# A change to a kernel

A Trainium2 kernel in raw Bass. Each change is traced through the code before it is run; then its result is given, and at the end why.

## The inputs

From the reference program:

~~~python
D_MODEL = 1024
BATCH = 1
SEQ = 256
DEPTH = 1
HEAD_DIM = 64
SB_HEADS = 8
DIL_GROUPS = ((128, 1), (512, 4), (2048, 16))
DIL_HEADS_PER_GROUP = 4
N_DIL_GROUPS = len(DIL_GROUPS)
DIL_HEADS = DIL_HEADS_PER_GROUP * N_DIL_GROUPS
SB_WIDTH = SB_HEADS * HEAD_DIM
DIL_WIDTH = DIL_HEADS * HEAD_DIM
DIL_OUT_WIDTH = DIL_HEADS_PER_GROUP * HEAD_DIM
IN_COLS = 3 * SB_WIDTH + 3 * DIL_WIDTH + 2 * D_MODEL
Q_BLOCK = 128
ROPE_THETA = 10000.0
PEER_HEADS = 8
PEER_NKEYS = 128
PEER_EXPERTS = PEER_NKEYS * PEER_NKEYS
PEER_QDIM = 256
PEER_HALF = PEER_QDIM // 2
PEER_TOPK = 16
PEER_TOKEN_CHUNK = 128
N_MOD = 6
EPS = 1e-6
PLE_DIM = 256
SGU_CHUNK = 128
SGU_GROUPS = 8
SGU_WIDTH = D_MODEL
SGU_GROUP_DIM = SGU_WIDTH // SGU_GROUPS
ATT_HEADS = 16
ATT_WIDTH = ATT_HEADS * HEAD_DIM
MOBA_BLOCK = 256
MOBA_TOPK = 3
Q_CHUNK = 64
REL_BUCKETS = 32
REL_MAX_DIST = 1024
D_FF = 4 * D_MODEL
SPLITS = (SGU_WIDTH, SGU_WIDTH, ATT_WIDTH, ATT_WIDTH, ATT_WIDTH, D_MODEL, D_MODEL)
def setup_inputs(seed=0):
    out = dict(first_inputs(seed))
    for name, value in second_inputs(seed + 1).items():
        if name != "x":
            out[name + "_2"] = value
    return out
def setup_inputs(seed=0):
    import zlib
    import numpy as np
    out = dict(_drawn_inputs(seed))
    spreads = {}
    factors = {'b_ada': 5.446,
     'g_mix': 8.0,
     'g_ffn': 6.124,
     'ln_v_g_2': 4.943,
     'ln_v_b_2': 8.0,
     'norm_ple_g_2': 26.278}
    for name, (base, spread) in spreads.items():
        noise = np.random.default_rng([zlib.crc32(name.encode()), seed]).standard_normal(out[name].shape)
        drawn = base * np.exp(spread * noise) if base else spread * noise
        out[name] = __import__('jax').numpy.asarray(drawn.astype(out[name].dtype))
    for name, factor in factors.items():
        out[name] = (out[name] * factor).astype(out[name].dtype)
    return out
~~~

## The kernel

This version passes the check below. Parts that the changes do not touch are left out, as marked.

~~~python
from contextlib import ExitStack
import numpy as np
import concourse.bass as bass
from concourse import mybir
F32 = mybir.dt.float32
U32 = mybir.dt.uint32
ALU = mybir.AluOpType
ACT = mybir.ActivationFunctionType
AX = mybir.AxisListType
P = 128
T, D = 256, 1024
TT, KC = T // P, D // P
HD = 64
SBW, DILW = 512, 768
SB_PAIRS = SBW // P
# ... lines 16 to 19 left out
NU = TT * NH
DFF = 4096
AH = 16
NBUCK = 32
PLE = 256
EPS = 1e-6
SCALE = HD ** -0.5
GELU_A, GELU_C = 0.044715, float(np.sqrt(2.0 / np.pi))
NEG = -1e30
LOWEST = -3.0e38
# ... lines 30 to 40 stand in the diff
FIRST += [(s, c) for c in range(KC) for s in ("ga", "gb")]
FIRST += [("br0", c) for c in range(KC)]
FIRST += [("out0", c) for c in range(KC)]
FIRST += [("lsv", j) for j in range(SB_PAIRS)] + [("q0", half) for half in (0, 1)]
FIRST += [("ldv", j) for j in range(4)] + [("q1", half) for half in (0, 1)]
FIRST += [("lga", 0), ("lgb", 0)]
GROUPS = [("v0", 4), ("v1", 4), ("bq0", 4), ("bk0", 4), ("bq1", 4), ("bk1", 4), ("va0", 4), ("va1", 4), ("u0", 4), ("u1", 4),
          ("ga0", 4), ("ga1", 4), ("gb0", 4), ("gb1", 4), ("plp", 2), ("wo0", 4), ("wo1", 4)]
GROUPS += [(f"ff1{g}", 4) for g in range(8)] + [("ff20", 16), ("ff21", 16), ("ple0", 4), ("ple1", 4)]
WINDOW = {name: w for w, (name, _) in enumerate(GROUPS)}
# ... lines 51 to 66 left out
SHARED = len(FIRST)
for phase in range(-1, NH):
    u = phase + 3
    if phase in (3, 4):
        what = "br1" if phase == 3 else "out1"
        FIRST += [(what, c) for c in range(3)] + [(f"q{u}", 0), (what, 3), (f"q{u}", 1)] + [(what, c) for c in range(4, KC)]
    elif phase < 3:
        FIRST += late_gates(phase)[2 if phase < 0 else 0:2] + [(f"q{u}", 0), (f"q{u}", 1)] + late_gates(phase)[2:]
    else:
        FIRST += [(f"q{u}", 0), (f"q{u}", 1)]
TURNS = 0
for n in range(LEAD + QUARTERS):
    if n >= LEAD:
        FIRST.append(("w0", n - LEAD))
    if has_turn(n):
        if TURNS // TOPK + NH + 3 < NU and TURNS % TOPK in (5, 7):
            FIRST.append((f"q{TURNS // TOPK + NH + 3}", TURNS % TOPK // 7))
        TURNS += 1
assert TURNS == NH * TOPK
ALONE = len(FIRST)
FIRST += [("w1", n) for n in range(QUARTERS)]
KEPT = {("q8", half): ("q7", half) for half in (0, 1)}
SLOT, BEFORE = {}, {}
loads, held = [0] * RING, [None] * RING
order = list(range(RING))
for n, name in enumerate(FIRST):
    if n == SHARED:
        order = list(range(VR, RING))
    elif n == ALONE:
        order += list(range(VR))
# ... lines 97 to 109 left out
LAST = ((("ple0", 0, 512), ("ple1", 512, 1024)), (("ple0", 0, 512), ("ple1", 512, 768), ("ple1b", 768, 1024)))
# ... lines 111 to 113 left out
    def tick(self):
        self.n += 1
        return self.sem
# ... lines 117 to 123 left out
def build(nc, A, K, out):
    with ExitStack() as ctx:
        def sb(name, shape, dt=F32):
            return ctx.enter_context(nc.sbuf_tensor(name, shape, dt))
        def sem(name):
            return ctx.enter_context(nc.semaphore(name))
        ident = sb("ident", [P, P])
        ones = sb("ones", [P, P])
        eps_cols = sb("eps", [P, 2])
        eps, eps4 = eps_cols[:, 0:1], eps_cols[:, 1:2]
        xT = sb("xT", [P, KC, T])
        hT = sb("hT", [P, KC, T])
        tmp = sb("tmp", [P, KC, T])
        merged = sb("merged", [P, KC, T])
        roots = sb("roots", [P, 2, T])
        rt, rstd = roots[:, 0, :], roots[:, 1, :]
# ... lines 140 to 143 left out
        col = {n: vecT[:, KC * i:KC * (i + 1)] for i, n in enumerate(VECTORS)}
# ... lines 145 to 147 left out
        mod = [modT[:, KC * i:KC * (i + 1)] for i in range(6)]
        gain = sb("gain", [P, 2, KC])
# ... lines 150 to 168 left out
        qs, ks = carve(SB_PAIRS, T), carve(SB_PAIRS, T)
# ... lines 170 to 192 left out
        ada_sum = carve(3, 512)
# ... lines 194 to 252 left out
        ps = {b: None for b in BANKS}
        for b in ("M0", "M1", "SA"):
            ps[b] = ctx.enter_context(nc.psum_tensor(f"ps_{b}", [P, 512], F32))[:, :]
# ... lines 256 to 258 left out
        ps["T0"], ps["T1"] = twin[:, 0:512], twin[:, 512:1024]
        ps["OT"] = ctx.enter_context(nc.psum_tensor("ps_OT", [P, 512], F32))[:, :]
        done = {b: sem(f"done_{b}") for b in BANKS}
        free = {b: sem(f"free_{b}") for b in BANKS}
        claims = {b: 0 for b in BANKS}
        use = {}
# ... lines 265 to 268 left out
        ada_in = [sem(f"ada_in{s}") for s in range(4)]
        ada_used, ada_ready, mod_ready = sem("ada_used"), sem("ada_ready"), sem("mod_ready")
        setup_done, silu_half, silu_ready = sem("setup_done"), sem("silu_half"), sem("silu_ready")
        sq_ready = sem("sq_ready")
        scaled, h_norm1, h_norm2 = sem("scaled"), sem("h_norm1"), sem("h_norm2")
# ... lines 274 to 298 left out
        def last_tanh(lo, hi):
            return z2 if hi <= 512 else sq2[:, lo - 512:hi - 512]
# ... lines 301 to 307 left out
        def produced(name):
            bank, n = use[name]
            return done[bank], n + 1
        def emptied(name):
            bank, n = use[name]
            return free[bank], n + 1
        def released(name):
            return free[use[name][0]]
# ... lines 316 to 318 left out
        def tile_tok(t):
            return slice(t * P, (t + 1) * P)
        @block.tensor
        def _(pe):
            mm = nc.tensor.matmul
            projections = [0]
            def claim(bank, name):
                n = claims[bank]
                claims[bank] += 1
                use[name] = (bank, n)
                if n > 0:
                    pe.wait_ge(free[bank], n)
                return ps[bank]
            def claim_m(name):
                projections[0] += 1
                return claim(f"M{(projections[0] + 1) % 2}", name)
            def finish(m, name):
                m.then_inc(done[use[name][0]], 1)
            def tile(name):
# ... lines 338 to 351 stand in the diff
                    tile(t)
                lo, n = SLOT[tiles[0]][0], len(tiles)
                for c in range(KC):
                    m = mm(bank[:, 0:n * P], hT[:, c, tile_tok(tt)], ring[:, lo:lo + n, c, :],
# ... lines 356 to 371 stand in the diff
                return slice(HD * (hh % 2), HD * (hh % 2) + HD)
            def stick_scores0():
                for j in range(SB_PAIRS):
                    pe.wait_ge(*emptied(("sq", j)))
                    pe.wait_ge(*emptied(("sk", j)))
                banks = claim("SA", ("score0", 0)), claim("S0", ("score0", 1))
                for j in range(SB_PAIRS):
                    for g in range(2):
                        r = head_rows(g)
                        m = mm(banks[g][:, j * P:(j + 1) * P], ks[r, j, 0:P], qs[r, j, 0:P], start=True, stop=True)
                        if j == SB_PAIRS - 1:
                            finish(m, ("score0", g))
            def stick_sums0(g):
                bank = claim(f"T{g}", ("sums0", g))
                pe.wait_ge(stick_sp, g + 1)
                finish(mm(bank, tri, sp[:, g, :], start=True, stop=True), ("sums0", g))
            def stick_out0():
                bank = claim("OT", "stick0")
                pe.wait_ge(*emptied(("sv", 0)))
                for g in range(2):
                    r = head_rows(g)
                    pe.wait_ge(stick_p, g + 1)
                    for j in range(SB_PAIRS):
                        h = 2 * j + g
                        m = mm(bank[r, j * P:(j + 1) * P], vs[:, 0, h * HD:(h + 1) * HD], ez[:, g, j * P:(j + 1) * P],
                               start=True, stop=True)
                finish(m, "stick0")
            def stick_scores1(g):
                r = head_rows(g)
                for b, keys, name in (("S0", 0, "score1k0"), ("S1", 1, "score1k1")):
                    bank = claim(b, (name, g))
                    for j in range(SB_PAIRS):
                        m = mm(bank[:, j * P:(j + 1) * P], ks[r, j, tile_tok(keys)], qs[r, j, P:T], start=True, stop=True)
                    finish(m, (name, g))
            def stick_sums1(g):
                old, new = claim("SA", ("sums1k0", g)), claim("S1", ("sums1k1", g))
                pe.wait_ge(stick_sp, 2 + g + 1)
                mm(old, tri, sp[:, 0, :], start=True, stop=False)
                finish(mm(old, ones[:, :], sp[:, 1, :], start=False, stop=True), ("sums1k0", g))
                finish(mm(new, tri, sp[:, 1, :], start=True, stop=True), ("sums1k1", g))
            def stick_out1(g):
                bank = claim("OT", ("stick1", g))
# ... lines 414 to 416 left out
                for j in range(SB_PAIRS):
                    h = 2 * j + g
                    for keys in range(2):
                        m = mm(bank[r, j * P:(j + 1) * P], vs[:, keys, h * HD:(h + 1) * HD],
                               ez[:, keys, j * P:(j + 1) * P], start=keys == 0, stop=keys == 1)
                finish(m, ("stick1", g))
            def rotate(x):
                for s, kind in enumerate(("dq", "dk")):
                    bank = claim(f"T{s}", ("rot", x, s))
                    pe.wait_ge(*emptied((kind, x)))
                    finish(mm(bank[:, 0:T], rot, raw[:, x % 2, s, :], start=True, stop=True), ("rot", x, s))
            def pair(i, g):
                return DIL_G * i + g
            def dil_scores0(i, h):
                bank = claim(("SA", "S0")[h], ("dil0", i, h))
                pe.wait_ge(roped_ready, pair(i, DIL_G - 1) + 1)
                r = head_rows(h)
                for g in range(DIL_G):
                    x = pair(i, g)
                    m = mm(bank[:, g * P:(g + 1) * P], roped[r, x, 0, 0:P], roped[r, x, 1, 0:P], start=True, stop=True)
                finish(m, ("dil0", i, h))
            def dil_turn0(i, h):
                bank = claim(f"T{h}", ("turn0", i, h))
# ... lines 440 to 442 left out
                finish(m, ("turn0", i, h))
            def dil_out0(i):
                bank = claim("OT", ("dilo0", i))
# ... lines 446 to 503 left out
            def out1(t, k):
                bank = claim_m((f"out{t}", k))
                w = tile((f"out{t}", k))
                for c in range(KC):
                    if k == 0:
                        pe.wait_ge(merged_tile, KC * t + c + 1)
                    m = mm(bank[:, 0:P], w[:, c, :], tile_merged[:, c, :], start=c == 0, stop=c == KC - 1)
                finish(m, (f"out{t}", k))
            def tile_norm(bank, name, nth):
                b = claim(bank, name)
                for c in range(KC):
                    pe.wait_ge(sq_ready, KC * nth + c + 1)
                    m = mm(b[:, 0:P], ones[:, :], squares[:, c, :], start=c == 0, stop=c == KC - 1)
                finish(m, name)
            def norm_part(c):
                pe.wait_ge(sq_ready, KC + c + 1)
                m = mm(ps["SA"][:, 0:P], ones[:, :], squares[:, c, :], start=c == 0, stop=c == KC - 1)
                if c == KC - 1:
                    finish(m, ("norm2", 0))
            def turn_rows(t, half, b):
                bank = claim(b, ("rows", t, half))
                for n in range(4):
                    c = 4 * half + n
                    pe.wait_ge(h_norm2, KC * t + c + 1)
                    m = nc.tensor.transpose(bank[:, n * P:(n + 1) * P], hT[:, c, tile_tok(t)], ident[:, :])
                finish(m, ("rows", t, half))
            def query(u, half):
                t, h = divmod(u, NH)
                name = (f"q{u}", half)
                bank = claim_m(name) if u < NH + 3 else claim("SA", name)
                w = tile(name)
                for c in range(KC):
                    if u in (0, NH) and half == 0:
                        pe.wait_ge(h_norm2, KC * t + c + 1)
                    m = mm(bank[:, 0:P], w[:, c, :], hT[:, c, tile_tok(t)], start=c == 0, stop=c == KC - 1)
                finish(m, (f"q{u}", half))
            def scores(u):
                bank = claim("OT", ("sub", u))
                for half in range(2):
                    pe.wait_ge(*emptied((f"q{u}", half)))
                    m = mm(bank[:, half * NK:(half + 1) * NK], qT[:, 2 * (u % 2) + half, :],
                           keysT[:, 2 * head_of(u) + half, :], start=True, stop=True)
                finish(m, ("sub", u))
            def half_scores(half):
                name = ("sub", 0, half)
                bank = claim(("OT", "T0")[half], name)
                pe.wait_ge(*emptied(("q0", half)))
                finish(mm(bank[:, 0:NK], qT[:, half, :], keysT[:, half, :], start=True, stop=True), name)
            def accumulate(u, k):
# ... lines 553 to 558 left out
                if first:
                    claim("T0", ("y", t, 0))
                    claim("T1", ("y", t, 1))
                pe.wait_ge(diag_ready, i + 1)
                pe.wait_ge(v_in[n % VR], 16 * (n // VR + 1))
                low = mm(twin[:, 0:512], dg[:, i % 8, :], v_ring[n % VR][:, 0:512], start=first, stop=last)
                high = mm(twin[:, 512:1024], dg[:, i % 8, :], v_ring[n % VR][:, 512:1024], start=first, stop=last)
                if last:
                    finish(low, ("y", t, 0))
                    finish(high, ("y", t, 1))
# ... lines 569 to 572 left out
            def turn_x(t, half):
                bank = claim(("S0", "S1")[half], ("xrows", t, half))
                for n in range(4):
                    c = 4 * half + n
                    pe.wait_ge(x_out1, KC * t + c + 1)
                    m = nc.tensor.transpose(bank[:, n * P:(n + 1) * P], xT[:, c, tile_tok(t)], ident[:, :])
                finish(m, ("xrows", t, half))
            def spread_gt2(half):
                bank = claim(("S0", "S1")[half], ("gt2", half))
                pe.wait_ge(diag2_ready, 1)
                m = mm(bank, ones[:, :], gt2_diag[:, 4 * half:4 * half + 4, :], start=True, stop=True)
                finish(m, ("gt2", half))
            pe.wait_ge(setup_done, 3)
            pe.wait_ge(vec_in, 16)
            pe.wait_ge(silu_ready, 1)
            bank = claim("SA", "norm1")
            for c in range(KC):
# ... lines 590 to 605 stand in the diff
            stick_sums0(0)
            stick_sums0(1)
            both_tiles(("dq", 0))
            both_tiles(("dk", 0))
            stick_out0()
            ada_columns(5)
            pe.wait_ge(const2_in, 5 * 16)
            both_tiles(("dq", 1))
            both_tiles(("dk", 1))
            rotate(0)
            both_tiles(("dq", 2))
            both_tiles(("dk", 2))
            rotate(1)
            both_tiles(("dq", 3))
            both_tiles(("dk", 3))
            rotate(2)
            ada_columns(6)
            both_tiles(("dq", 4))
            both_tiles(("dk", 4))
# ... lines 625 to 628 left out
            both_tiles(("dq", 5))
            both_tiles(("dk", 5))
            rotate(4)
            ada_columns(7)
# ... lines 633 to 640 left out
            ada_columns(8)
            for c in range(KC):
# ... lines 643 to 647 left out
                elif c == 2:
                    ada_columns(9)
# ... lines 650 to 655 left out
            for k in range(KC):
                out1(0, k)
                if k == 1:
                    claim("SA", ("norm2", 0))
# ... lines 660 to 662 left out
            ada_columns(10)
            ada_columns(11)
# ... lines 665 to 668 left out
            for half in range(2):
                turn_rows(0, half, f"T{half}")
# ... lines 671 to 674 left out
            values(("lsv", 1), 1, [("lsv", j) for j in range(SB_PAIRS)])
# ... lines 676 to 894 left out
        def last_use(name):
            what, n = name
            if what == "q7":
                return ("q8", n)
            if what == "sv":
                return ("sv", 0)
            if what == "lsv":
                return ("lsv", 1)
            if what == "dv":
                return ("dvA", 0) if n < 4 else ("dvB", 1)
            if what == "ldv":
# ... lines 906 to 908 left out
        def _(eng):
            eng.dma_start(vecT[:, :], K["vecT"]).then_inc(vec_in, 16)
            eng.dma_start(xT[:, :, :].rearrange("p c t -> p (c t)"), A["x"]).then_inc(x_in, 16)
            for dst, n in ((tri, "tri"), (stick_neg, "stick_neg")):
                eng.dma_start(dst, K[n]).then_inc(const_in, 16)
            def source(name):
                what, n = name
                if what in ("sq", "sk", "sv", "lsv"):
                    return w_in_v[:, ("q", "k", "v").index(what[-1]) * SB_PAIRS + n, :]
                if what in ("dq", "dk"):
                    i, g = divmod(n, DIL_G)
                    return w_in_v[:, 12 + 6 * ("dq", "dk").index(what) + 2 * g + i, :]
                if what in ("dv", "ldv"):
                    return w_in_v[:, 24 + n, :]
                if what[-2:] in ("ga", "gb"):
                    return w_in_v[:, 30 + KC * ("ga", "gb").index(what[-2:]) + n, :]
                if what in ("br0", "br1"):
                    return w_br_v[:, n, :]
                if what in ("out0", "out1"):
                    return w_out_v[:, n, :]
                if what in ("w0", "w1"):
                    return w_second_v[:, n, :]
                return w_pq_v[:, 2 * head_of(int(what[1:])) + n, :]
            def first_tiles(lo, hi):
                for name in FIRST[lo:hi]:
                    if name in KEPT:
                        continue
                    slot, _ = SLOT[name]
                    free_slot(name, slot)
                    src = source(name)
                    n = src.shape[1]
                    eng.dma_start(ring[:, slot].rearrange("p c n -> p (c n)")[:, 0:n], src).then_inc(tile_in[slot], 16)
            def free_slot(name, slot):
                held = BEFORE[name]
                if name[0] == "w1" and slot < VR and held[0] != "w1":
                    eng.wait_ge(v_used, rows["PE"])
                    eng.wait_ge(v_added, rows["DVE"])
                elif held is None:
                    return
                elif held[0] in ("w0", "w1") and isinstance(quarter_done[held], int):
                    eng.wait_ge(w_used, quarter_done[held])
                elif held[0] in ("w0", "w1"):
# ... lines 951 to 958 stand in the diff
            eng.dma_start(keysT[:, :, :].rearrange("p a b -> p (a b)"), A["peer_keys"]).then_inc(key_in, 16)
            first_tiles(12, FIRST.index(("q9", 0)))
            eng.wait_ge(*produced(("out1", KC - 1)))
            eng.wait_ge(h_norm2, TT * KC)
            eng.dma_start(sgu_mask, K["sgu_mask"]).then_inc(mask_in, 16)
            eng.dma_start(sguT.rearrange("p a b -> p (a b)"), A["w_sgu_spatial_2"]).then_inc(mask_in, 16)
            eng.dma_start(pT[:, :, :].rearrange("p a b -> p (a b)"), A["p_2"]).then_inc(tables_in, 16)
            eng.dma_start(rel0.rearrange("p a b -> p (a b)"), A["rel0"]).then_inc(tables_in, 16)
            eng.dma_start(bsT, A["b_sgu_spatial_2"]).then_inc(tables_in, 16)
            eng.dma_start(vec_a, A["g_final"].partition_broadcast(P)).then_inc(vec_a_in, 16)
            eng.dma_start(vec_b, A["ln_v_g_2"].partition_broadcast(P)).then_inc(vec_b_in, 16)
            first_tiles(FIRST.index(("q9", 0)), ALONE - 12)
            for n in range(VR):
                first_tiles(ALONE + 4 + n, ALONE + 5 + n)
                first_tiles(ALONE - 12 + n, ALONE - 11 + n)
            first_tiles(ALONE - 4, ALONE + 4)
            eng.wait_ge(u_used, NU * TOPK)
            eng.dma_start(rel1.rearrange("p a b -> p (a b)"), A["rel1"]).then_inc(rel1_in, 16)
            first_tiles(ALONE + RING, len(FIRST))
            eng.wait_ge(o_ready, 2)
# ... lines 979 to 985 stand in the diff
            nc.gpsimd.memset(eps4, 4 * EPS).then_inc(setup_done, 1)
            pool.wait_ge(ada_in[3], 16)
            for ch in range(4, 12):
                if ch < 6:
                    pool.wait_ge(*produced(("ada", ch - 4)))
                else:
                    pool.wait_ge(ada_used, ch - 5)
                pool.dma_start(ada_slots[ch % 2], w_ada_v[ch]).then_inc(ada_in[ch % 2], 16)
            def gather_u(u, k):
# ... lines 995 to 1000 left out
            def gather_v(u, k):
# ... lines 1002 to 1004 left out
                else:
                    for name in reversed(FIRST[:SHARED]):
# ... lines 1007 to 1023 left out
        def _(act):
            st = Steps(act_step)
            F = nc.scalar.activation
            def copy(name, dst, width=T):
                act.wait_ge(*produced(name))
                F(dst, ps[use[name][0]][:, 0:width], ACT.Copy).then_inc(released(name), 1)
            def own():
                act.wait_ge(st.sem, st.now())
            def stick_soft0(g):
# ... lines 1033 to 1037 left out
                F(ez[:, g, :], ez[:, g, :], ACT.Ln, bias=ones[:, 0:1]).then_inc(stick_ln, 1)
# ... lines 1039 to 1041 left out
            def stick_take(name, r, t):
                act.wait_ge(*produced(name))
                F(osb[r, :, tile_tok(t)], ps["OT"][r, :].rearrange("p (j t) -> p j t", t=P), ACT.Copy)\
                    .then_inc(free["OT"], 1)
            def stick_old(g):
                act.wait_ge(*produced(("score1k0", g)))
                F(zm[:, 0, :], ps["S0"], ACT.Copy, scale=SCALE).then_inc(free["S0"], 1)
            def stick_soft1(g):
# ... lines 1050 to 1055 left out
                F(ez, ez, ACT.Ln, bias=ones[:, 0:1]).then_inc(stick_ln, 1)
# ... lines 1057 to 1064 left out
            def dil_scale(t, i, h):
                n = (384, 768)[t]
                act.wait_ge(dil_inv, 4 * t + 2 * i + h + 1)
                F(sd[:, h, 0:n], sd[:, h, 0:n], ACT.Copy, scale=dil_rcp[:, h:h + 1]).then_inc(dil_p, 1)
            def dil_take(t, i):
                act.wait_ge(*produced((f"dilo{t}", i)))
                F(odl[:, i, tile_tok(t)], ps["OT"][:, 0:P], ACT.Copy).then_inc(free["OT"], 1)
            def turned0(i, h):
                copy(("turn0", i, h), pt[:, h, 0:384], 384)
            def turned1(i, h):
                for part in range(2):
                    copy(("turn1", i, h, part), pt[:, h, 384 * part:384 * (part + 1)], 384)
            def tile_squares(t, c):
                F(squares[:, c, :], xT[:, c, tile_tok(t)], ACT.Square).then_inc(sq_ready, 1)
            def tile_root(name, t):
                act.wait_ge(*produced(name))
                F(rt[:, tile_tok(t)], ps[use[name][0]][:, 0:P], ACT.Sqrt, bias=eps, scale=1.0 / D)\
                    .then_inc(released(name), 1)
# ... lines 1083 to 1089 stand in the diff
                copy((f"q{u}", half), qT[:, 2 * (u % 2) + half, :], P)
            def score_take(u):
                act.wait_ge(*produced(("sub", u)))
                F(sub[:, u % 3].rearrange("p a n -> p (a n)"), ps["OT"][:, 0:2 * NK], ACT.Copy).then_inc(free["OT"], 1)
            def gate_expo(u):
                s = u % 2
                act.wait_ge(best_ready, u + 1)
                F(gate_w[:, s, :], best[:, s, :], ACT.Exp, bias=gate_n[:, s, :], accum_out=gate_s[:, s, :])\
                    .then_inc(gate_exp, 1)
            def gelu_tanh(u):
                act.wait_ge(act_arg, u + 1)
                F(act_t[:, u % 2, :], act_b[:, u % 2, :], ACT.Tanh, scale=GELU_C).then_inc(act_tanh, 1)
            def diagonal(u, k):
# ... lines 1103 to 1109 left out
                F(dg[:, i % 8, :], ident[:, :], ACT.Copy, scale=wgt[:, u % 2, k:k + 1]).then_inc(diag_ready, 1)
            def gate_tile(t, s, c, name):
                act.wait_ge(*produced(name))
                F(gate[:, t * KC + c, s, :], ps[use[name][0]][:, 0:P], ACT.Tanh, scale=0.5).then_inc(released(name), 1)
            act.wait_ge(vec_in, 16)
            F(silu_c[:, 0, :], col["c"], ACT.Tanh, scale=0.5).then_inc(silu_half, 1)
            act.wait_ge(setup_done, 3)
            F(warm[:, 0:1], eps, ACT.Sqrt)
            act.wait_ge(x_in, 16)
            for c in range(KC):
# ... lines 1120 to 1141 stand in the diff
            for g in range(2):
                stick_prob0(g)
            dil_raw(0)
            stick_take("stick0", slice(0, P), 0)
            for x in range(1, 5):
                dil_raw(x)
            for h in range(2):
                dil_expo(0, 0, h)
            dil_raw(5)
            for h in range(2):
                dil_scale(0, 0, h)
            copy(("dvA", 0), vd[:, 0, 0:512], 512)
            turned0(0, 0)
            copy(("dvB", 0), vd[:, 0, 512:768])
            turned0(0, 1)
            copy(("dvB", 1), vd[:, 1, 512:768])
            dil_take(0, 0)
            for c in range(KC):
                for s, name in enumerate((("ga", c), ("gb", c))):
# ... lines 1161 to 1177 left out
            for half in range(2):
                query_take(0, half)
                copy(("sub", 0, half), sub[:, 0, half, :], NK)
            for half in range(2):
                copy(("rows", 0, half), h_rows[0][:, half * 512:(half + 1) * 512], 512)
# ... lines 1183 to 1186 left out
            def beside(phase, k):
                at = (phase, k)
                if at == (-1, 1):
                    stick_soft1(0)
                    copy(("lsv", 1), vs[:, 1, :], SBW)
                    copy(("ldvA", 1), vd[:, 1, 0:512], 512)
                elif at == (-1, 6):
                    stick_prob1(0)
                elif at == (-1, 9):
                    stick_take(("stick1", 0), slice(0, HD), 1)
# ... lines 1197 to 1201 left out
                elif at == (0, 5):
                    stick_take(("stick1", 1), slice(HD, P), 1)
# ... lines 1204 to 1272 left out
            def gelu_take(name, t, n):
# ... lines 1274 to 1278 left out
                F(z2, ps[use[(name, t)][0]], ACT.Copy, scale=col2[:, R4:R4 + 1]).then_inc(released((name, t)), 1)
# ... lines 1280 to 1284 left out
            def scaled_copy(name, t, dst):
                act.wait_ge(*produced((name, t)))
                F(dst, ps[use[(name, t)][0]], ACT.Copy, scale=col2[:, R4:R4 + 1]).then_inc(released((name, t)), 1)
            def turned(name, dst):
                act.wait_ge(*produced(name))
                F(dst, ps[use[name][0]].rearrange("p (c t) -> p c t", t=P), ACT.Copy).then_inc(released(name), 1)
# ... lines 1291 to 1304 left out
            def gate_tanh(name, t, n):
# ... lines 1306 to 1310 left out
                F((z2, sq2)[n % 2], ps[use[(name, t)][0]], ACT.Tanh, scale=col2[:, R4H:R4H + 1])\
                    .then_inc(released((name, t)), 1)
# ... lines 1313 to 1316 left out
            def taken(t, w, q):
# ... lines 1318 to 1382 left out
                elif 18 <= w <= 25 and q == 0:
# ... lines 1384 to 1386 left out
                    F((z2, sq2)[g % 2], ps[use[name][0]], ACT.Relu).then_inc(released(name), 1)
                elif 18 <= w <= 25 and q == 3:
# ... lines 1389 to 1391 left out
                    F(ffT[:, 4 * g:4 * g + 4, :], ps[use[name][0]].rearrange("p (c t) -> p c t", t=P), ACT.Square)\
                        .then_inc(released(name), 1)
# ... lines 1394 to 1421 left out
            def ple_tanh(t, part):
                name, lo, hi = LAST[t][part]
                act.wait_ge(r6_ready, t + 1)
                act.wait_ge(*produced((name, t)))
                F(last_tanh(lo, hi), ps[use[(name, t)][0]][:, 0:hi - lo], ACT.Tanh, scale=col2[:, R6H:R6H + 1])\
                    .then_inc(released((name, t)), 1)
                act.wait_ge(*emptied((name, t)))
                act.sem_inc(ple_th, 1)
            def last_squares(t, part):
                _, lo, hi = LAST[t][part]
                act.wait_ge(x_ple, 2 * t + part + 1)
                square_sum(t, x_tok[:, t, lo:hi], v_att[:, 1, lo:hi], X7_SQ + part).then_inc(last_sq, 1)
            def second_block(t, step):
# ... lines 1435 to 1442 left out
                for w, (name, count) in enumerate(GROUPS):
# ... lines 1444 to 1457 left out
                F(half_of(o_tok, 0), half_of(o_tok, 0), ACT.Copy, scale=col2[:, R7:R7 + 1]).then_inc(st.tick(), 1)
# ... lines 1459 to 1479 left out
            def no_step():
                pass
            second_block(0, gather_step)
            second_block(1, no_step)
        @block.vector
        def _(dve):
            st = Steps(dve_step)
            V = nc.vector
            def own():
# ... lines 1489 to 1499 stand in the diff
                        m = V.tensor_scalar(a, w, silu_c[:, 1, 0:1], None, ALU.mult)
                    else:
                        own()
                        m = V.scalar_tensor_tensor(a, w, silu_c[:, 1, c:c + 1], a, ALU.mult, ALU.add)
                    if c < KC - 1:
                        m.then_inc(st.tick(), 1)
                m.then_inc(ada_ready, 1)
                if ch >= 4:
                    dve.wait_ge(ada_ready, ch + 1)
                    dve.sem_inc(ada_used, 1)
            def ada_bias(ch):
                bank = ps[use[("ada", ch)][0]]
                dve.wait_ge(*produced(("ada", ch)))
                V.tensor_tensor(modT[:, 4 * ch:4 * ch + 4], bank[:, 0:4], b_ada_col[:, 4 * ch:4 * ch + 4], ALU.add)\
                    .then_inc(released(("ada", ch)), 1)
                dve.wait_ge(*emptied(("ada", ch)))
                dve.sem_inc(mod_ready, 1)
            def masked(n):
                return stick_neg.unsqueeze(1).broadcast_to([P, n, P])
            def heads(ap):
                return ap.rearrange("p (h t) -> p h t", t=P)
            def stick_mask0(g):
                dve.wait_ge(*produced(("score0", g)))
                V.scalar_tensor_tensor(heads(zm[:, g, :]), heads(ps[use[("score0", g)][0]]), SCALE, masked(4), ALU.mult, ALU.add)\
                    .then_inc(released(("score0", g)), 1)
# ... lines 1525 to 1529 left out
            def stick_less0(g):
                dve.wait_ge(*produced(("sums0", g)))
                V.tensor_tensor(zm[:, g, :], zm[:, g, :], ps[f"T{g}"], ALU.subtract).then_inc(released(("sums0", g)), 1)
                dve.wait_ge(*emptied(("sums0", g)))
                dve.sem_inc(stick_d, 1)
            def stick_mask1(g):
# ... lines 1536 to 1538 left out
                V.scalar_tensor_tensor(heads(zm[:, 1, :]), heads(ps["S1"]), SCALE, masked(4), ALU.mult, ALU.add)\
                    .then_inc(released(("score1k1", g)), 1)
# ... lines 1541 to 1545 left out
            def stick_less1(g):
                dve.wait_ge(*produced(("sums1k0", g)))
                V.tensor_tensor(zm[:, 0, :], zm[:, 0, :], ps["SA"], ALU.subtract).then_inc(released(("sums1k0", g)), 1)
                dve.wait_ge(*produced(("sums1k1", g)))
                V.tensor_tensor(zm[:, 1, :], zm[:, 1, :], ps["S1"], ALU.subtract).then_inc(released(("sums1k1", g)), 1)
# ... lines 1551 to 1553 left out
            def turn_pair(x):
                if x > 0:
                    dve.wait_ge(roped_ready, x)
                for s in range(2):
                    dve.wait_ge(*produced(("rot", x, s)))
                    V.tensor_tensor(rope_b[:, s, :], ps[f"T{s}"][:, 0:T], sinT, ALU.mult).then_inc(free[f"T{s}"], 1)
                V.tensor_tensor(rope_a, raw[:, x % 2], cosT.unsqueeze(1).broadcast_to([P, 2, T]), ALU.mult)\
# ... lines 1561 to 1565 left out
            def dil_mask0(i, h):
                bank = ps[use[("dil0", i, h)][0]]
                dve.wait_ge(*produced(("dil0", i, h)))
                V.scalar_tensor_tensor(sd[:, h, 0:384], bank[:, 0:384], SCALE, dil_neg[:, 0:384], ALU.mult, ALU.add)\
                    .then_inc(released(("dil0", i, h)), 1)
                dve.wait_ge(*emptied(("dil0", i, h)))
                V.tensor_reduce(dil_neg_max[:, h:h + 1], sd[:, h, 0:384], AX.X, ALU.max, negate=True).then_inc(dil_max, 1)
            def dil_mask1(i, h):
                for part, (name, lo, hi) in enumerate((("dil1a", 0, 512), ("dil1b", 512, 768))):
                    dve.wait_ge(*produced((name, i, h)))
                    V.scalar_tensor_tensor(sd[:, h, lo:hi], ps[f"S{part}"][:, 0:hi - lo], SCALE,
                                           dil_neg[:, 384 + lo:384 + hi], ALU.mult, ALU.add)\
                        .then_inc(released((name, i, h)), 1)
# ... lines 1579 to 1584 left out
            def merge(t, c):
# ... lines 1586 to 1591 left out
                V.scalar_tensor_tensor(b, gate[:, t * KC + c].rearrange("p a n -> p (a n)"), 1.0, bank[:, 0:2 * P],
                                       ALU.add, ALU.mult).then_inc(released((f"br{t}", c)), 1)
                dve.wait_ge(*emptied((f"br{t}", c)))
                V.tensor_tensor(tile_merged[:, c, :], b[:, 0:P], b[:, P:2 * P], ALU.add).then_inc(merged_tile, 1)
            def out1_update(t, k):
# ... lines 1597 to 1599 left out
                V.scalar_tensor_tensor(xs, bank[:, 0:P], half_gt1[:, k:k + 1], xs, ALU.mult, ALU.add)\
                    .then_inc(released((f"out{t}", k)), 1)
                dve.wait_ge(*emptied((f"out{t}", k)))
                dve.sem_inc(x_out1, 1)
            def tile_inverse(name, t):
                dve.wait_ge(*emptied(name))
                V.reciprocal(rstd[:, tile_tok(t)], rt[:, tile_tok(t)]).then_inc(st.tick(), 1)
                own()
            def tile_scale(t):
                tile_inverse(("norm2", t), t)
                for half in range(2):
                    cs = slice(4 * half, 4 * half + 4)
                    V.tensor_tensor(squares[:, cs, :], xT[:, cs, tile_tok(t)],
                                    rstd[:, tile_tok(t)].unsqueeze(1).broadcast_to([P, 4, P]), ALU.mult).then_inc(scaled, 1)
# ... lines 1614 to 1629 left out
            def route_best(u):
                own()
                V.tensor_copy(i16f, i16).then_inc(st.tick(), 1)
                V.tensor_tensor(cand, s16[:, 0, :].unsqueeze(2).broadcast_to([P, TOPK, TOPK]),
                                s16[:, 1, :].unsqueeze(1).broadcast_to([P, TOPK, TOPK]), ALU.add).then_inc(st.tick(), 1)
                top16(best[:, u % 2, :], pos, cand.rearrange("p a b -> p (a b)"), cand_w)
            def route_index(u):
# ... lines 1637 to 1643 left out
                V.tensor_tensor(hot, pos_f.rearrange("p a k -> p (a k)").unsqueeze(2).broadcast_to([P, 2 * TOPK, TOPK]),
                                iota.unsqueeze(1).broadcast_to([P, 2 * TOPK, TOPK]), ALU.is_equal).then_inc(st.tick(), 1)
                own()
                for half in range(2):
                    part = hot[:, half * TOPK:(half + 1) * TOPK, :]
                    V.tensor_tensor(part, part, i16f[:, half, :].unsqueeze(1).broadcast_to([P, TOPK, TOPK]), ALU.mult)\
# ... lines 1650 to 1684 left out
                    .then_inc(st.tick(), 1)
                dve.wait_ge(act_tanh, u + 1)
                V.scalar_tensor_tensor(act_a[:, s, :], act_t[:, s, :], 1.0, x, ALU.add, ALU.mult).then_inc(st.tick(), 1)
                own()
                V.tensor_tensor(wgt[:, s, :], act_a[:, s, :], gate_w[:, s, :], ALU.mult).then_inc(wgt_ready, 1)
            dve.wait_ge(silu_half, 1)
            V.tensor_scalar(silu_c[:, 0, :], silu_c[:, 0, :], 0.5, 0.5, ALU.mult, ALU.add).then_inc(st.tick(), 1)
            own()
            V.tensor_tensor(silu_c[:, 1, :], silu_c[:, 0, :], col["c"], ALU.mult).then_inc(silu_ready, 1)
            dve.wait_ge(silu_ready, 1)
# ... lines 1695 to 1711 stand in the diff
            for g in range(2):
                stick_mask0(g)
            for g in range(2):
                stick_soft0(g)
            for g in range(2):
                stick_less0(g)
            ada_chunk(5)
            ada_bias(5)
            dve.wait_ge(const2_in, 5 * 16)
            turn_pair(0)
            ada_chunk(6)
            turn_pair(1)
            turn_pair(2)
            ada_bias(6)
            ada_chunk(7)
# ... lines 1727 to 1733 left out
            ada_bias(7)
            ada_chunk(8)
            turn_pair(5)
            ada_bias(8)
            ada_chunk(9)
# ... lines 1739 to 1742 left out
            ada_bias(9)
            ada_chunk(10)
            ada_chunk(11)
            V.scalar_tensor_tensor(gain[:, 1, :], mod[4], 1.0, col["g_ffn"], ALU.add, ALU.mult).then_inc(st.tick(), 1)
            V.tensor_scalar(half_gt1[:, :], mod[2], 0.5, None, ALU.mult).then_inc(st.tick(), 1)
# ... lines 1748 to 1753 left out
            ada_bias(10)
            ada_bias(11)
# ... lines 1756 to 1841 left out
            def residual(t):
# ... lines 1843 to 1847 left out
                for half in range(2):
                    name = ("y", t, half)
                    dve.wait_ge(*produced(name))
                    V.tensor_tensor(half_of(product, half), ps[use[name][0]], half_of(gt2_row, half), ALU.mult)\
                        .then_inc(released(name), 1)
# ... lines 1853 to 1862 left out
            def turned(name, dst, gains):
                dve.wait_ge(*produced(name))
                V.tensor_tensor(dst, ps[use[name][0]].rearrange("p (c t) -> p c t", t=P),
                                gains.unsqueeze(2).broadcast_to([P, 4, P]), ALU.mult).then_inc(released(name), 1)
            def half_turned(name, t, half, dst, gains):
                cs = slice(4 * half, 4 * half + 4)
# ... lines 1869 to 1902 left out
            def second_soft(t, a):
# ... lines 1904 to 1907 left out
                for g in range(2):
                    name = ("s", t, a, g)
                    dve.wait_ge(*produced(name))
                    V.scalar_tensor_tensor(s[:, 2 * g * W:2 * (g + 1) * W].rearrange("p (j k) -> p j k", k=W),
                                           ps[use[name][0]][:, 0:2 * W].rearrange("p (j k) -> p j k", k=W), SCALE,
                                           table[:, 4 * a + g:4 * a + g + 3:2, :], ALU.mult, ALU.add)\
                        .then_inc(released(name), 1)
# ... lines 1915 to 1921 left out
            def second_take(t, a):
# ... lines 1923 to 1925 left out
                V.tensor_tensor(y_b[:, a * 256:(a + 1) * 256].rearrange("p (h d) -> p h d", d=HD),
                                ps["SA"][:, 0:256].rearrange("p (h d) -> p h d", d=HD),
                                soft_inv[:, 4 * a:4 * a + 4].unsqueeze(2).broadcast_to([P, 4, HD]), ALU.mult)\
                    .then_inc(released(name), 1)
            def mix_take(t, half):
# ... lines 1931 to 1937 left out
                m.then_inc(released(name), 1)
# ... lines 1939 to 1951 left out
            def out2_add(t, half):
# ... lines 1953 to 1955 left out
                V.scalar_tensor_tensor(xs, ps[use[name][0]], 0.25, xs, ALU.mult, ALU.add).then_inc(released(name), 1)
# ... lines 1957 to 1965 left out
            def ff2_add(t, half):
# ... lines 1967 to 1970 left out
                V.scalar_tensor_tensor(xs, ps[use[name][0]], c2(R5), xs, ALU.mult, ALU.add).then_inc(released(name), 1)
                dve.wait_ge(*emptied(name))
                dve.sem_inc(x_ff2, 1)
            def ple_add(t, part):
                _, lo, hi = LAST[t][part]
                th, xs = last_tanh(lo, hi), x_tok[:, t, lo:hi]
                dve.wait_ge(ple_th, 2 * t + part + 1)
                dve.wait_ge(*emptied((f"plp{lo // 512}", t)))
                V.scalar_tensor_tensor(th, th, 1.0, ple[:, lo:hi], ALU.add, ALU.mult).then_inc(st.tick(), 1)
# ... lines 1980 to 2053 left out
            def second_block(t, step):
# ... lines 2055 to 2073 left out
                for part in range(1, len(LAST[t])):
                    ple_add(t, part)
                    if part == len(LAST[t]) - 1:
                        _, lo, hi = LAST[t][part]
# ... lines 2078 to 2111 left out
    half = HD // 2
# ... lines 2113 to 2123 left out
    before = np.where(p[:, None] < p[None, :], 0, NEG)
# ... lines 2125 to 2194 left out
~~~

## The check

Each version is built for the chip and then run in the instruction-level simulator with its race detector on. The run must end, and the outputs must be finite and agree with the reference within bounds. A version can fail by a data race, a semaphore race, a deadlock, NaN or inf, wrong values, a read of memory that it has not written, or a refusal by the build. The simulator fills memory that was never written with NaN and refuses most reads of bytes that still belong to an earlier tile.

## Change 1, to the kernel above

~~~diff
--- before.py
+++ after.py
@@ -30,11 +30,14 @@
 RING = 12
 EARLY = 6
 UR, VR = 6, 8
-BY_TENSOR = (2, 2, 1, 1) + 8 * (0,)
+BY_TENSOR = (2, 1, 2, 2) + 8 * (0,)
+CHUNKS = (0, 2, 1, 3) + tuple(range(4, 12))
+NTH = {ch: n for n, ch in enumerate(CHUNKS)}
 ARENA = 28964
 BANKS = ("M0", "M1", "SA", "S0", "S1", "T0", "T1", "OT")
 VECTORS = ("c", "g_mix", "g_ffn", "g_final", "norm_mix_g_2", "norm_ffn_g_2", "norm_ple_g_2", "norm_final_g_2")
-FIRST = [(s, j) for lo in (0, 2) for j in (lo, lo + 1) for s in ("sq", "sk")]
+STICKS = [(s, j) for j in range(SB_PAIRS) for s in ("sq", "sk")]
+FIRST = list(STICKS)
 FIRST += [("sv", j) for j in range(SB_PAIRS)]
 FIRST += [(s, x) for x in range(6) for s in ("dq", "dk")]
 FIRST += [("dv", j) for j in range(6)]
@@ -338,14 +341,25 @@
                 slot, landed = SLOT[name]
                 pe.wait_ge(tile_in[slot], landed)
                 return ring[:, slot]
-            def both_tiles(name, fresh=False):
+            def both_tiles(name):
                 bank = claim_m(name)
                 w = tile(name)
                 for c in range(KC):
-                    if fresh:
-                        pe.wait_ge(h_norm1, c + 1)
                     m = mm(bank[:, 0:T], w[:, c, :], hT[:, c, :], start=c == 0, stop=c == KC - 1)
                 finish(m, name)
+            def stick_half(i, half):
+                name, b = STICKS[i], ("M0", "M1", "T0", "T1")[i % 4]
+                if half == 0:
+                    use[name] = (b, claims[b])
+                    claims[b] += 1
+                lo = i // 4 * T
+                w = tile(name)
+                for c in range(4 * half, 4 * half + 4):
+                    if i == 0:
+                        pe.wait_ge(h_norm1, c + 1)
+                    m = mm(ps[b][:, lo:lo + T], w[:, c, :], hT[:, c, :], start=i < 4 and c == 0, stop=c == KC - 1)
+                if half == 1:
+                    finish(m, name)
             def values(name, tt, tiles):
                 bank = claim_m(name)
                 for t in tiles:
@@ -356,16 +370,16 @@
                            start=c == 0, stop=c == KC - 1)
                 finish(m, name)
             def ada_columns(ch):
-                bank = claim("S0" if ch in (0, 2, 10) else "S1", ("ada", ch))
+                bank = claim("S0" if ch in (0, 1, 10) else "S1", ("ada", ch))
                 if ch < 4:
                     pe.wait_ge(ada_in[ch], 16)
                     for b in range(BY_TENSOR[ch]):
                         for c in range(KC):
                             mm(bank[:, b:b + 1], ada_slots[ch][:, c, b * P:(b + 1) * P], silu_c[:, 1, c:c + 1],
                                start=c == 0, stop=c == KC - 1)
-                pe.wait_ge(ada_ready, ch + 1)
+                pe.wait_ge(ada_ready, NTH[ch] + 1)
                 for b in range(BY_TENSOR[ch], 4):
-                    m = mm(bank[:, b:b + 1], ada_sum[:, ch % 3, b * P:(b + 1) * P], ones[:, 0:1],
+                    m = mm(bank[:, b:b + 1], ada_sum[:, NTH[ch] % 3, b * P:(b + 1) * P], ones[:, 0:1],
                            start=True, stop=True)
                 finish(m, ("ada", ch))
             def head_rows(hh):
@@ -590,16 +604,17 @@
                 pe.wait_ge(sq_ready, c + 1)
                 m = mm(bank[:, 0:T], ones[:, :], tmp[:, c, :], start=c == 0, stop=c == KC - 1)
             finish(m, "norm1")
-            for ch in range(4):
-                ada_columns(ch)
-            both_tiles(("sq", 0), fresh=True)
-            for name in (("sk", 0), ("sq", 1), ("sk", 1)):
-                both_tiles(name)
-            both_tiles(("sq", 2))
-            both_tiles(("sk", 2))
-            ada_columns(4)
-            both_tiles(("sq", 3))
-            both_tiles(("sk", 3))
+            ada_columns(0)
+            ada_columns(2)
+            for i in range(len(STICKS)):
+                stick_half(i, 0)
+                if i == 4:
+                    ada_columns(1)
+            ada_columns(3)
+            for i in range(len(STICKS)):
+                stick_half(i, 1)
+                if i == 5:
+                    ada_columns(4)
             pe.wait_ge(const_in, 2 * 16)
             stick_scores0()
             values(("sv", 0), 0, [("sv", j) for j in range(SB_PAIRS)])
@@ -951,8 +966,12 @@
                     eng.wait_ge(*produced(quarter_done[held]))
                 else:
                     eng.wait_ge(*produced(last_use(held)))
+            eng.wait_ge(ada_in[2], 16)
+            first_tiles(0, 3)
+            eng.wait_ge(ada_in[1], 16)
+            first_tiles(3, 6)
             eng.wait_ge(ada_in[3], 16)
-            first_tiles(0, 12)
+            first_tiles(6, 12)
             for dst, n in ((rot, "rot"), (cosT, "cos"), (sinT, "sin"), (dil_neg, "dil_neg"), (iota, "iota")):
                 eng.dma_start(dst, K[n]).then_inc(const2_in, 16)
             eng.dma_start(ident[:, :], K["ident"]).then_inc(ident_in, 16)
@@ -979,7 +998,7 @@
             eng.dma_start(out[0, tile_tok(1), 512:1024], o_tok[:, 512:1024]).then_inc(out_done, 16)
         @block.gpsimd
         def _(pool):
-            for ch in range(4):
+            for ch in CHUNKS[:4]:
                 pool.dma_start(ada_slots[ch], w_ada_v[ch]).then_inc(ada_in[ch], 16)
             nc.gpsimd.memset(ones[:, :], 1.0).then_inc(setup_done, 1)
             nc.gpsimd.memset(eps, EPS).then_inc(setup_done, 1)
@@ -1083,7 +1102,7 @@
             def tile_shift(t):
                 for c in range(KC):
                     if c % 4 == 0:
-                        act.wait_ge(scaled, 2 * t + 1 + c // 4 + 1)
+                        act.wait_ge(scaled, 2 + 2 * t + c // 4 + 1)
                     F(hT[:, c, tile_tok(t)], squares[:, c, :], ACT.Identity, bias=mod[3][:, c:c + 1],
                       scale=gain[:, 1, c:c + 1]).then_inc(h_norm2, 1)
             def query_take(u, half):
@@ -1120,22 +1139,23 @@
                 F(tmp[:, c, :], xT[:, c, :], ACT.Square).then_inc(sq_ready, 1)
             act.wait_ge(*produced("norm1"))
             F(rt[:, :], ps["SA"][:, 0:T], ACT.Sqrt, bias=eps, scale=1.0 / D).then_inc(free["SA"], 1)
-            act.wait_ge(scaled, 1)
             for c in range(KC):
+                if c % 4 == 0:
+                    act.wait_ge(scaled, c // 4 + 1)
                 F(hT[:, c, :], tmp[:, c, :], ACT.Identity, bias=mod[0][:, c:c + 1], scale=gain[:, 0, c:c + 1])\
                     .then_inc(h_norm1, 1)
-            def pair_take(j):
-                copy(("sq", j), qs[:, j, :])
-                copy(("sk", j), ks[:, j, :])
+            def stick_copy(i):
+                what, j = STICKS[i]
+                lo = i // 4 * T
+                act.wait_ge(*produced(STICKS[i]))
+                F((qs, ks)[i % 2][:, j, :], ps[use[STICKS[i]][0]][:, lo:lo + T], ACT.Copy).then_inc(released(STICKS[i]), 1)
             def dil_raw(x):
                 if x > 1:
                     act.wait_ge(roped_ready, x - 1)
                 copy(("dq", x), raw[:, x % 2, 0, :])
                 copy(("dk", x), raw[:, x % 2, 1, :])
-            pair_take(0)
-            pair_take(1)
-            pair_take(2)
-            pair_take(3)
+            for i in range(len(STICKS)):
+                stick_copy(i)
             for g in range(2):
                 stick_soft0(g)
             copy(("sv", 0), vs[:, 0, :], SBW)
@@ -1489,11 +1509,11 @@
                 dve.wait_ge(st.sem, st.now())
             def ada_chunk(ch):
                 lo = BY_TENSOR[ch] * P
-                a = ada_sum[:, ch % 3, lo:]
+                a = ada_sum[:, NTH[ch] % 3, lo:]
                 slot = ada_slots[ch if ch < 4 else ch % 2]
                 dve.wait_ge(ada_in[ch if ch < 4 else ch % 2], 16 if ch < 4 else 16 * (ch // 2))
-                if ch >= 3:
-                    dve.wait_ge(mod_ready, ch - 2)
+                if NTH[ch] >= 3:
+                    dve.wait_ge(mod_ready, NTH[ch] - 2)
                 for c in range(KC):
                     w = slot[:, c, lo:]
                     if c == 0:
@@ -1695,17 +1715,27 @@
             ada_chunk(0)
             dve.wait_ge(*emptied("norm1"))
             V.reciprocal(rstd[:, :], rt[:, :]).then_inc(st.tick(), 1)
+            def norm_half(half):
+                cs = slice(4 * half, 4 * half + 4)
+                V.tensor_tensor(tmp[:, cs, :], xT[:, cs, :], rstd[:, :].unsqueeze(1).broadcast_to([P, 4, T]), ALU.mult)\
+                    .then_inc(st.tick(), 1)
+            def gain_half(half):
+                cs = slice(4 * half, 4 * half + 4)
+                own()
+                V.scalar_tensor_tensor(gain[:, 0, cs], mod[1][:, cs], 1.0, col["g_mix"][:, cs], ALU.add, ALU.mult)\
+                    .then_inc(scaled, 1)
+            ada_chunk(2)
+            own()
+            norm_half(0)
+            ada_bias(0)
+            ada_bias(2)
+            gain_half(0)
+            norm_half(1)
             ada_chunk(1)
-            own()
-            V.tensor_tensor(tmp[:, :, :], xT[:, :, :], rstd[:, :].unsqueeze(1).broadcast_to([P, KC, T]), ALU.mult)\
-                .then_inc(st.tick(), 1)
-            ada_bias(0)
-            ada_chunk(2)
             ada_bias(1)
             ada_chunk(3)
-            ada_bias(2)
             ada_bias(3)
-            V.scalar_tensor_tensor(gain[:, 0, :], mod[1], 1.0, col["g_mix"], ALU.add, ALU.mult).then_inc(scaled, 1)
+            gain_half(1)
             dve.wait_ge(const_in, 2 * 16)
             ada_chunk(4)
             ada_bias(4)
~~~

### Trace

1. The hunks, in order.
 - `BY_TENSOR` becomes (2,1,2,2,...). `CHUNKS`=(0,2,1,3,4..11) and its inverse `NTH` are added. `STICKS` lists sq0, sk0, sq1, sk1, ..., sk3, and `FIRST` starts with it.
 - `both_tiles` loses `fresh`. `stick_half` is new: banks M0, M1, T0, T1, columns `lo` = 0 or 256, and `use` and `claims` set by hand.
 - `ada_columns` puts chunks 0, 1 and 10 on S0; `ada_ready` and `ada_sum` are indexed by `NTH`.
 - PE order: ada 0, ada 2, eight first halves with ada 1 after i=4, ada 3, eight second halves with ada 4 after i=5.
 - SP releases tiles 0-2, 3-5 and 6-11 behind `ada_in` 2, 1 and 3. Pool loads chunks in `CHUNKS` order.
 - `tile_shift` waits `scaled` one higher. ACT waits `scaled` twice for hT. `stick_copy` replaces `pair_take`.
 - DVE: `ada_chunk` uses `NTH`; `norm_half` and `gain_half` replace the whole-width operations.

2. Tile order. The old comprehension gives sq0, sk0, sq1, sk1, sq2, ..., which is exactly `STICKS`, so `SLOT` and `BEFORE` keep their values. A stick tile is now read twice, but `finish` comes only at half 1, so a refill waiting on `produced` of that name follows the second read.

3. Does the DVE chunk order match the counts? DVE runs chunks 0, 2, 1, 3, 4, so `ada_ready` reaches 1..5 in that order. PE waits `NTH[ch] + 1`: 1 for ch 0, 2 for ch 2, 3 for ch 1, 4 for ch 3, 5 for ch 4. Biases run 0, 2, 1, 3, 4. Chunk 3 (`NTH` 3) takes `ada_sum` row 0 and waits `mod_ready` 1, after bias 0. Chunk 4 takes row 1 (held by chunk 2) and waits `mod_ready` 2, after bias 2. These agree.

4. S banks: ada 0 is (S0,0), ada 2 (S1,0), ada 1 (S0,1), ada 3 (S1,1), ada 4 (S1,2). Each claim waits for the earlier biases. Pool's ch 4 reloads slot 0 after `produced(("ada",0))`, and ch 5 reloads slot 1 after `produced(("ada",1))` = done[S0] >= 2. PE has by then waited on the DVE chunk through `ada_ready`, so both readers of the slot are covered. With `BY_TENSOR` = 1 for chunk 1, PE makes column 0 and DVE starts at 128. Sums cover columns 1 to 3, and every column is written.

5. Can this order hang? PE's first half needs `h_norm1` 1..4, hence `scaled` 1, from `gain_half(0)` after biases 0 and 2. PE has issued both columns before. PE's ada 1 needs `ada_ready` 3: DVE reaches chunk 1 after `norm_half(1)`, with no wait on later PE work. Bias 1 waits ada 1; PE gets there after five first halves. Ada 3 precedes every second half, so bias 3 and `gain_half(1)` run and `scaled` reaches 2. ACT's c = 4..7 then supply `h_norm1` 8, which is not itself waited on before half 1. That leads to the next question.

6. What guards hT[:, 4:8] for PE in half 1? At i == 0 the wait is `pe.wait_ge(h_norm1, c + 1)` inside `for c in range(4 * half, ...)`, giving 5, 6, 7, 8 in half 1. The guard exists, and later i follow on the same queue.

7. Data for hT: c < 4 needs modT columns 0-3 (chunk 0) and 8-11 (chunk 2); c >= 4 needs chunks 1 and 3. `norm_half(0)` follows `own()`, which covers the reciprocal. Each `gain_half` starts with `own()`, so the tmp write has completed before `scaled` rises. The biases wait on `emptied` before `mod_ready`, so mod[1] has landed. `norm_half(1)` writes tmp chunks 4-7 while ACT reads 0-3: disjoint.

8. `scaled` is 2 after the first norm. `tile_shift` at t=0 waits 3 and 4, at t=1 waits 5 and 6, matching two increments per `tile_scale`.

9. Values in PSUM. i=0, c=0 has start=True on M0 and clears the bank's written bits; columns 0-255 get written. i=4, c=0 has start=False on columns 256-511: bits clear, so it overwrites, and later ones add. All 128 partitions are written. No start falls between the halves in those banks. The two open groups use disjoint columns and one clear, which the Trainium skill's PSUM page names as a working idiom. The sums are right.

10. Counts on M and T. M0 carries use 0 (sq0) and use 1 (sq2), `claims` = 2. sv then claims M0 and waits free[M0] >= 2, both from ACT. sums0 claims T0 with n=2, likewise. `stick_less0` waits free[T0] >= 3, its own increment. All bookkeeping closes.

11. What orders PE and ACT within one bank? `stick_half` sets `use[name] = (b, claims[b])` and never waits on `free[b]`. The removed `both_tiles` went through `claim_m`, whose wait held PE off a bank until ACT had emptied it. In the second pass, i=0 finishes and done[M0] becomes 1. ACT's `stick_copy(0)` waits for that and reads M0 columns 0-255. PE goes on with i=1 (M1), 2 (T0), 3 (T1) and then i=4, writing M0 columns 256-511 from c=4. Its only wait is `tile(name)`, satisfied long before. Nothing makes i=4 wait for free[M0] = 1. The same holds for i=5 on M1, 6 on T0 and 7 on T1.

12. The bytes are disjoint, but bank and all four quadrants are the same. The Trainium skill's PSUM page says that a TensorE write and a ScalarE read of one bank and quadrant at once collide even at disjoint columns, and that semaphores must guard by bank. In time, three half projections lie between finish and next write, at least twelve 256-column matmuls, over 1.2 µs even warm, against an ACT copy of a few hundred ns. Actual overlap is therefore unlikely; only timing separates them, though, and no semaphore does.

13. Remaining: SP's wait on `ada_in[1]` >= 16. The second increment there starts only after PE saw the first 16, so different increments cannot meet it. `stick_scores0` waits all eight `emptied`, covering qs and ks.

14. Weighing: order, counts, values and progress all close. The one open place is ACT's copy from M0, M1, T0 or T1 against PE's second-half writes to the same bank, with the free wait gone. It is present on every schedule as an unordered pair. It is missed only if the detector judges by bytes or by actual time overlap. The forecast is a PSUM bank conflict, first at M0 between `stick_copy(0)` and `stick_half(4, 1)`.

Verdict before the run: it fails with a data race (chance of passing: 37 in 100).

### Result

The version failed with a data race.

~~~text
PsumBankConflict: PSUM bank conflict (core 0): PE WRITE(ps_M0) and the earlier Activation READ(ps_M0) both use PSUM bank 0, partitions 0-31, and nothing orders them: the earlier instruction is Activation instruction #20 and engine PE is only synchronized with Activation instructions through #19.
Prior Instruction I-7150 : ACT Activation wait:S[done_M0]>=1 out=[dt.float32@arena_set+4096:[[28964, 128], [1, 256]]] in=[dt.float32@ps_M0_set:[[512, 128], [1, 256]], 0, 1, 0] func=ActivationFunctionType.Copy  update:S[free_M0]++1
Current Instruction I-215 :  PE Matmult wait:S[tile_in4]>=16 out=[dt.float32@ps_M0_set+256:[[512, 128], [1, 256]]] in=[dt.float32@hT_set+1024:[[2048, 128], [1, 256]], dt.float32@ring_set+4608:[[12288, 128], [1, 128]]] start_tensor_calc=False stop_tensor_calc=False tile_size=(128, 128) tile_position=(0, 0) 
~~~

## Trying a fix

Step 11 found this fault. The PE write to `ps_M0_set+256` under `tile_in4` is `stick_half(4, 1)`; the Activation read updating `free_M0` is `stick_copy(0)`. The same wait on the earlier tenant's `emptied` count is needed for M1, T0 and T1.

~~~diff
--- before.py
+++ after.py
@@ -355,4 +355,6 @@
                 lo = i // 4 * T
                 w = tile(name)
+                if half == 1 and i >= 4:
+                    pe.wait_ge(*emptied(STICKS[i - 4]))
                 for c in range(4 * half, 4 * half + 4):
                     if i == 0:
~~~

For i = 4 to 7 the wait is for count 1 of `free` on M0, M1, T0 and T1, which `stick_copy(i - 4)` supplies once half 1 of that tile has finished. ACT needs nothing later from PE for it, so no cycle forms. The second increment of each `free` follows the guarded group, and later claims still wait for 2. The remaining risk is a hidden fault in the reordered chunks or in left-out lines. Chance of passing: 88 in 100.

The patched version stopped with an error in the simulator.

~~~text
RuntimeError: I-216: start=False matmul into ps_M0 outside an open accumulation group in that PSUM bank (none started, already stopped, or the data belongs to another group): missing start=True?
~~~

### A second try, on top of the first

The bank conflict is gone; the first cause held, and a second fault that it hid now shows. The message refuses a `start=False` write into `ps_M0` outside an open group. In the second pass, `stick_half(0, 1)` issues `stop=True` at c = 7. The next tenant of M0 is `stick_half(4, 1)`, whose c = 4 has `start=False`; its half 0 passed while the group that i = 0 opened was still open. Change 1 gives the two tiles one start but two stops, on M1, T0 and T1 alike. A start at c = 4 would overwrite half 0's sums, so the only stop must come from i = 4 to 7. ACT must then copy neither tile before that stop: each copy waits for its bank's second tile, `done` at 2. That wait also orders the bank's accesses, so the first try's PE wait must go, or PE and ACT would wait on each other.

~~~diff
--- before.py
+++ after.py
@@ -355,10 +355,9 @@
                 lo = i // 4 * T
                 w = tile(name)
-                if half == 1 and i >= 4:
-                    pe.wait_ge(*emptied(STICKS[i - 4]))
                 for c in range(4 * half, 4 * half + 4):
                     if i == 0:
                         pe.wait_ge(h_norm1, c + 1)
-                    m = mm(ps[b][:, lo:lo + T], w[:, c, :], hT[:, c, :], start=i < 4 and c == 0, stop=c == KC - 1)
+                    m = mm(ps[b][:, lo:lo + T], w[:, c, :], hT[:, c, :], start=i < 4 and c == 0,
+                           stop=i >= 4 and c == KC - 1)
                 if half == 1:
                     finish(m, name)
@@ -1150,5 +1149,5 @@
                 what, j = STICKS[i]
                 lo = i // 4 * T
-                act.wait_ge(*produced(STICKS[i]))
+                act.wait_ge(*produced(STICKS[i % 4 + 4]))
                 F((qs, ks)[i % 2][:, j, :], ps[use[STICKS[i]][0]][:, lo:lo + T], ACT.Copy).then_inc(released(STICKS[i]), 1)
             def dil_raw(x):
~~~

Each of the four banks now has one start, at i below 4, and one stop, at i from 4. ACT reads both column halves after `done` reaches 2, past PE's last stick write there. Both `finish` calls and both `free` increments remain, so later claims still find 2. PE's second pass waits on no stick copy, so no cycle forms. The risk is a hidden fault in the reordered chunks, or a stop tracked per columns rather than per bank. Chance of passing: 85 in 100.

The patched version passed the check.

The pass confirms one start and one stop per shared bank, with both copies after the stop. The patch cures the conflict (not run on a chip) and makes each of `stick_copy(0)` to `stick_copy(3)` wait for the second tile of its bank; `stick_copy(0)` may still run beside the second halves of tiles 5 to 7, which write other banks. The Trainium skill's PSUM page allows a synchronised mid-group read on hardware, and no run tried one here. M1, T0 and T1 were not tested alone.

## Why change 1 failed

The rule for the first fault is the one that step 12 quotes: two engines on one bank and quadrant must be ordered, even at disjoint columns. The kernel before the change went through `claim_m`, where `pe.wait_ge(free[bank], n)` held PE off until ACT had emptied the bank.

The second fault has its own rule, which the first try's run shows: the simulator takes the `start=False` matmuls of this kernel only while a group is open in that bank, and a `stop=True` on other columns of the bank closes it. Before the change `both_tiles` gave each projection its own claim, start and stop, with no second tile open in the bank. The PSUM page says that `last_mm` has no observable effect on hardware, so this refusal concerns how the group is declared, not a sum that the chip would get wrong.

A chip collides only if both accesses overlap in time. Twelve matmuls stand between, so overlap is unlikely but unguarded; not run.

The trace in hindsight. The forecast was right about the conflict. Step 11 decided it, with "Its only wait is `tile(name)`", and step 12 supplied the bank-and-quadrant rule. The result settles the doubt in step 14: the detector judges by bank and missing order, not by bytes or elapsed time. Step 9 followed the written bits and the starts but not the stops, so the trace did not foresee the second refusal, which the conflict hid. Step 14 is therefore wrong to call the conflict the one open place. Step 12's interval (12 × 256 / 2.4 GHz, about 1.28 µs) is an estimate, not run. The pairs for i=5, 6 and 7 follow from the same code, though no message names them.

To carry over. When a change packs two results into one PSUM bank and fills them in separate passes, check that semaphore waits put each other engine's read of the first either after the last TensorE write to the same bank and quadrant, or between two such writes; disjoint columns do not suffice. For the simulator, check also that the stop flag comes only with the last matmul of all that share the start.
